# A change to a kernel

A Trainium2 kernel in raw Bass. Each change is traced through the code before it is run; then its result is given, and at the end why.

## The inputs

From the reference program:

~~~python
D_MODEL = 1024
BATCH = 1
SEQ = 512
DEPTH = 1
DEC_BATCH = 8
DEC_SEQ = 4
PAST_LEN = 1024
PAGE_SIZE = 128
HEAD_DIM = 64
NSA_WIDTH = 3 * D_MODEL // 4
NSA_HEADS = NSA_WIDTH // HEAD_DIM
NSA_GROUPS = 2
NSA_HPG = NSA_HEADS // NSA_GROUPS
CMP_LEN = 32
CMP_STRIDE = 16
CMP_HID = 64
SLC_BLOCK = 64
N_SELECT = 16
WINDOW = 512
Q_BLOCK = 64
FORCE_SCORE = 1e4
RWKV_WIDTH = 3 * D_MODEL // 4
RWKV_HEAD_DIM = 64
RWKV_HEADS = RWKV_WIDTH // RWKV_HEAD_DIM
DECAY_LORA = 64
ICL_LORA = 64
GATE_LORA = 128
RWKV_SPLITS = (RWKV_WIDTH, RWKV_WIDTH, RWKV_WIDTH, DECAY_LORA, ICL_LORA, GATE_LORA)
RWKV_PROJ = 3 * RWKV_WIDTH + DECAY_LORA + ICL_LORA + GATE_LORA
GN_EPS = 64e-5
MEM_TOKENS = 256
MEM_HEADS = 4
MEM_WIDTH = D_MODEL // 2
MEM_HEAD_DIM = MEM_WIDTH // MEM_HEADS
N_BRANCHES = 3
D_FF = ((-(-8 * D_MODEL // 3) + 255) // 256) * 256
NSA_KV_COLS = 3 * 2 * NSA_GROUPS * HEAD_DIM
RMS_EPS = 1e-6
kernel_name = 'nsa_rwkv7_memory_hybrid_step'
~~~

The reference program's inputs, by name, type and shape:

~~~text
x_prompt: float32 [1, 512, 1024]
x_sample: float32 [8, 4, 1024]
cache_cmp_k: float32 [1, 80, 128, 2, 64]
cache_cmp_v: float32 [1, 80, 128, 2, 64]
cache_slc_k: float32 [1, 80, 128, 2, 64]
cache_slc_v: float32 [1, 80, 128, 2, 64]
cache_win_k: float32 [1, 8, 512, 2, 64]
cache_win_v: float32 [1, 8, 512, 2, 64]
state_rwkv_shift: float32 [1, 8, 2560]
state_rwkv_wkv: float32 [1, 8, 12, 64, 64]
cache_mem_k: float32 [1, 8, 256, 4, 128]
cache_mem_v: float32 [1, 8, 256, 4, 128]
page_table: int32 [8, 8]
mem_prompt: float32 [1, 256, 1024]
attn_norm: float32 [1, 1024]
w_in: float32 [1, 1024, 7716]
cmp_pe_k: float32 [1, 32, 64]
cmp_w1_k: float32 [1, 2048, 64]
cmp_b1_k: float32 [1, 64]
cmp_w2_k: float32 [1, 64, 64]
cmp_pe_v: float32 [1, 32, 64]
cmp_w1_v: float32 [1, 2048, 64]
cmp_b1_v: float32 [1, 64]
cmp_w2_v: float32 [1, 64, 64]
rwkv_mu: float32 [1, 2560]
rwkv_w0: float32 [1, 768]
rwkv_w2: float32 [1, 64, 768]
rwkv_a0: float32 [1, 768]
rwkv_a2: float32 [1, 64, 768]
rwkv_g2: float32 [1, 128, 768]
rwkv_kk: float32 [1, 768]
rwkv_ka: float32 [1, 768]
rwkv_rk: float32 [1, 12, 64]
rwkv_ln_g: float32 [1, 768]
rwkv_ln_b: float32 [1, 768]
mem_norm: float32 [1, 1024]
w_mem_kv: float32 [1, 1024, 1024]
w_o_nsa: float32 [1, 768, 1024]
w_o_rwkv: float32 [1, 768, 1024]
w_o_mem: float32 [1, 512, 1024]
w_out: float32 [1, 1024, 1024]
ffn_norm: float32 [1, 1024]
w_gate: float32 [1, 1024, 2816]
w_up: float32 [1, 1024, 2816]
w_down: float32 [1, 2816, 1024]
final_norm: float32 [1024]
~~~

## The kernel

This version passes the check below. Parts that the changes do not touch are left out, as marked.

~~~python
import numpy as np
from contextlib import ExitStack
import concourse.bass as bass
from concourse import mybir
F32 = mybir.dt.float32
I32 = mybir.dt.int32
BF16 = mybir.dt.bfloat16
ALU = mybir.AluOpType
ACT = mybir.ActivationFunctionType
AX = mybir.AxisListType.X
P = 128
D = 1024
# ... lines 13 to 20 left out
MEM_H, MEM_T = 4, 256
PAST, PAGE = 1024, 128
NPG = PAST // PAGE
N_PHYS = NB * NPG * 5 // 4
WIN = 512
# ... lines 26 to 37 left out
T_Q, T_KV, T_MQ, N_IN = 0, 6, 12, 16
# ... lines 39 to 54 left out
def _segments():
    at = 0
    for name, n in (("ident", P), ("causal", P), ("cmpmask", QT * NC_P), ("cmp01", QT * NC_P),
# ... lines 58 to 61 left out
        SEG[name] = (at, at + n)
        at += n
    return at
N_CONST = _segments()
def constants():
    c = np.zeros((P, N_CONST), np.float32)
    def put(name, a):
# ... lines 69 to 71 left out
        assert a.shape[1] == hi - lo, (name, a.shape)
# ... lines 73 to 117 left out
def layout(i):
    f = lambda n: np.asarray(i[n])
    w = f("w_in")[0]
    at = np.cumsum([0, 768, 768, 36, 2560, 512, 3072])
    wq, wkv, wgn, wr, wmq, wmg = (w[:, a:b] for a, b in zip(at[:-1], at[1:]))
# ... lines 123 to 151 left out
    return {
# ... lines 153 to 159 left out
        "page_table": f("page_table").reshape(1, NB * NPG),
        "win_kT": f("cache_win_k")[0].reshape(NB, WIN, P).transpose(0, 2, 1),
        "win_v": f("cache_win_v")[0].reshape(NB, WIN, P),
        "mem_kT": f("cache_mem_k")[0].transpose(0, 3, 2, 1),
        "mem_v": f("cache_mem_v")[0].reshape(NB, MEM_T, MEM_H * P),
# ... lines 165 to 190 left out
def results(r):
# ... lines 192 to 198 left out
    mkv = r["mem_kv"].reshape(1, 1, MEM_T, 2, MEM_H, P)
# ... lines 200 to 211 left out
        self.engine, self.sem, self.n = engine, sem, 0
    def __call__(self, instruction):
        instruction.then_inc(self.sem, 1)
        self.n += 1
        self.engine.wait_ge(self.sem, self.n)
def program(nc, A):
    with ExitStack() as ctx:
        def sb(name, shape, dt=F32):
            return ctx.enter_context(nc.sbuf_tensor("sb_" + name, shape, dt))
        def sem(name):
            return ctx.enter_context(nc.semaphore(name))
        acc = [ctx.enter_context(nc.psum_tensor(f"acc{n}", [P, 2, 512], F32)) for n in range(4)]
        cst = sb("cst", [P, N_CONST])
        vec = sb("vec", [P, N_VEC])
        wgn = sb("wgn", [P, KT, 36])
        ring = sb("ring", [P, RING, D])
        onsaT = sb("onsaT", [P, HPG, T])
        omemT = sb("omemT", [P, MEM_H, T])
        gates_tm = sb("gates_tm", [P, QT + 1, 36])
        gates_s = sb("gates_s", [P, TS])
        stat = sb("stat", [P, 24])
        page_ids = sb("page_ids", [1, NB * NPG], I32)
        work = sb("work", [P, KT * T + 35200])
        at = [0]
        def region(start, *shape):
            if start is None:
                start = at[0]
            n = int(np.prod(shape))
            at[0] = start + n
            assert at[0] <= 35200, at[0]
            ap = work[:, KT * T + start:KT * T + start + n]
            names = "abcd"[:len(shape)]
            if len(shape) == 1:
                return ap
            return ap.rearrange(f"p ({' '.join(names)}) -> p {' '.join(names)}",
                                **dict(zip(names[1:], shape[1:])))
        def const(name, rows=P):
            lo, hi = SEG[name]
            return cst[0:rows, lo:hi]
        def v(name, k, n=1):
            return vec[:, VEC[name] + k:VEC[name] + k + n]
        ident = const("ident")
        LO, HI = slice(0, HALF_T), slice(HALF_T, T)
        hT = region(-KT * T, KT, T)
        qT = region(0, 6, T)
        kvT = region(None, 6, T)
        mqT = region(None, 4, T)
        in_all = region(0, N_IN, T)
        att0 = at[0]
        v_tm = region(None, 2, QT + 1, P)
        smp0 = at[0]
        mkT = region(None, MEM_H, MEM_T)
        mem_tm = region(None, 2, D)
        PROB_AT = at[0]
        bf_ident = region(PROB_AT + 2 * T, P // 2).bitcast(BF16)
# ... lines 267 to 274 stand in the diff
        b1 = region(None, 1)
        w2 = region(None, HD)
        att1 = at[0]
        hid = region(att1, NG, TS)
        kcT = region(None, TS)
        vc = region(None, P)
        c_shift = region(None, NG, HPG, NC_P)
        c_prob = region(None, HPG, NG, 32)
        c_probT = region(None, HPG // 2, P)
        moved_at = at[0]
        assert at[0] <= att1 + 3390
        om = omemT[:].rearrange("p h t -> p (h t)")
# ... lines 287 to 292 stand in the diff
        k_apart = region(-KT * T, 2, 4096)[:, :, 0:3 * NPG * P].rearrange("p b (n k c) -> p b n k c", k=3, c=P)
        k_pages = [region(smp1, 2, NPG, 3, P), k_apart]
        K_BUF, KEYS_IN = (0, 0, 1, 0), (2 * (NPG + 1) * 16, 4 * (NPG + 1) * 16, 2 * (NPG + 2) * 16, (5 * NPG + 4) * 16)
        spare = smp1 + 7168 + 2 * CMP // 2 * P
        k_win = [region(smp1 + 6144, 2, WIN)] * 2 + [region(spare + n * 2 * WIN, 2, WIN) for n in range(2)]
        v_slc = [ring[:, 0:4, :].rearrange("p b (n c) -> p b n c", c=P), region(smp0, 4, NPG, P)]
        v_win = [[ring[:, 4, b * WIN:(b + 1) * WIN].rearrange("p (n c) -> p n c", c=P) for b in range(2)]
                 + [region(3072 - KT * T + b * WIN, WIN // P, P) for b in range(2)],
                 [region(smp0 + 4096 + b * WIN, WIN // P, P) for b in range(4)]]
        hid_s = region(smp0 + 6144, NG, 2, NC_S)
        kc_s = region(None, 2, NC_S)
        assert at[0] <= smp1
        vc_s = region(T_CK * T, NB, P)
        assert at[0] <= T_SK * T
        sprobT = region(None, NG, 14, P)
        o_rows = region(None, 2, 6, HD)
        assert at[0] <= att0
        W0, WN0, C0 = 0, WIN, WIN + 2 * TS
        N0, S0, S_END = C0 + NC_S, C0 + NC_S + TS, C0 + NC_S + TS + PAST
        assert att1 + 3390 == att1 + NG * S_END
        scores = region(att1, 2, NG, S_END)
        score1 = att1 + NG * S_END
        A_CONV, A_SMALL, A_VC, A_KC = 0, P + 1, 2 * P, 2 * P
        IMP_AT, DVE_OUT = ((1, 0), (2, 1)), (0, 1, 2, 4, 5)
        segment = lambda name, n: cst[:, SEG[name][0]:SEG[name][0] + n]
        q_rows = cst[:, SEG["reset"][0] + 6 * TS:SEG["reset"][0] + 6 * TS + NB * 32].rearrange("p (b n) -> p b n", b=NB)
        new_k = segment("reset", 2 * TS).rearrange("p (k t) -> p k t", k=2)
        new_mq = cst[:, SEG["reset"][0] + 2 * TS:SEG["reset"][0] + 6 * TS].rearrange("p (h t) -> p h t", h=MEM_H)
        grep = segment("gram_p", 3 * HPG * TS).rearrange("p (n t) -> p n t", t=TS)
        imp = wgn[:].rearrange("p k c -> p (k c)")[:, 0:NG * 130].rearrange("p (g n) -> p g n", g=NG)
        o_gated = [o_rows[:, h].rearrange("p a b -> p (a b)")[:, 0:288].rearrange("p (s x) -> p s x", s=3) for h in range(2)]
        mem_at = [-KT * T + b * D for b in (0, 1, 2, 4, 5)] + [smp1 + b * D for b in (7, 8, 9, 10, 0, 1, 2, 3, 4, 5, 6)]
        mem_k = [[region(a, MEM_H, MEM_T) for a in mem_at[8 * h:8 * h + 4]] for h in range(2)]
        mem_v = [[region(a, 2, MEM_H * P) for a in mem_at[8 * h + 4:8 * h + 8]] for h in range(2)]
        mem_q = region(2048, 2, 4, MEM_H, 32)
        mem_p = region(score1 - 2048, 2, MEM_T)
        mem_pT = region(None, 2, 2, P)
        mem_o = region(None, 2, MEM_H * P)
        rwT = region(0, N_RW, T)
        rT, kT, vT = rwT[:, R_R:R_R + PAIRS], rwT[:, R_K:R_K + PAIRS], rwT[:, R_V:R_V + PAIRS]
        zT = region(None, PAIRS, T)
        R_BT = at[0]
        bT = region(None, PAIRS, T)
        bonusT = region(None, PAIRS, T)
        scan0 = at[0]
        kkT = region(scan0, PAIRS, T)
        tmp = region(None, 10, T)
        lw_w = region(None, 6 * P)
        shift9 = region(None, 20, NB)
        shift_now = region(None, 20, 1 + NB)
        mu1 = region(None, N_RW)
        ka1 = region(None, PAIRS)
        at_memT = at[0]
        gd_sig = region(32800, T)
        lw_g = region(None, 6 * P)
        assert at[0] == 34112
# ... lines 349 to 353 left out
        assert at[0] <= 32800
# ... lines 355 to 357 left out
        assert at[0] <= scan0 + PAIRS * T
# ... lines 359 to 364 left out
        assert at[0] <= scan0 + 16 * T
# ... lines 366 to 368 left out
        assert at[0] <= scan0 + PAIRS * T
# ... lines 370 to 373 left out
        assert at[0] <= smp1
        h_moved = [region(moved_at, 2, KT // 2, HALF_T), region(32800, KT // 2, HALF_T)]
        gn_slot = [const("reset"), region(32192, T)]
        assert moved_at + 2 * KT // 2 * HALF_T <= 32192 and at[0] <= 32800
# ... lines 378 to 393 left out
        S = region(None, PAIRS, C)
        w_s = region(None, PAIRS, C)
        assert at[0] <= 32800
        S_s = region(R_V * T, NB, PAIRS, C)
        S_out = region(scan0, PAIRS, NB, C)
        assert at[0] <= smp1 + 7168
# ... lines 400 to 403 left out
        at[0] += P
        assert at[0] <= att0
        yT = region(smp0, PAIRS, T)
        G = 3 * T
        assert at[0] + 2 * G <= smp1
        SIG_AT = (at[0], at[0] + G, score1, score1 + G, -KT * T, -KT * T + G, smp1, smp1 + G)
        SIG_GROUP = (0, 1, 2, 2, 3, 3, 4, 4)
        sig = [region(a, 3, T) for a in SIG_AT]
        assert SIG_AT[5] + G <= 4 * D - KT * T and SIG_AT[6] + G <= smp1 + 3 * D and SIG_AT[3] + G <= 35200
# ... lines 413 to 421 left out
        assert at[0] <= smp0 + KT * T
        m_sums = region(SIG_AT[0], 3, KT // 2, HALF_T)
        assert at[0] <= SIG_AT[1] + G
        n_sums = region(smp1 + 3264, 3, HPG // 2, HALF_T)
        kept_m = region(None, 2, 2, HALF_T)
        assert at[0] <= smp1 + 7 * D
# ... lines 428 to 458 left out
        spilled, sig_in = [sem("spilled0"), sem("spilled1")], [sem(f"sig_in{n}") for n in range(5)]
# ... lines 460 to 463 left out
        k_in, v_in, mk_in, mv_in = map(two, ("k_in", "v_in", "mk_in", "mv_in"))
# ... lines 465 to 467 left out
        sq_done, v_late = sem("sq_done"), sem("v_late")
# ... lines 469 to 471 left out
        ms_norm, ms_ft = sem("ms_norm"), sem("ms_ft")
        last_keys_in, LAST_KEYS = sig_in[SIG_GROUP[-1]], 16 * NPG
# ... lines 474 to 476 left out
        cs_mm, cs_shift, cs_exp, cs_prob, cs_turn, cs_copied, cs_out, cs_o = map(
            sem, ("cs_mm", "cs_shift", "cs_exp", "cs_prob", "cs_turn", "cs_copied", "cs_out", "cs_o"))
# ... lines 479 to 497 left out
        x_at = [*x_in[0:2], *mk_in, *mv_in, v_late, out_stored]
# ... lines 499 to 514 left out
        N_FILL = N_IN + 3 * KT
# ... lines 516 to 547 left out
        assert PLANNED[0] == STEPS7
# ... lines 549 to 572 left out
        def _(sp):
            def load(n, s, wait=None):
                if wait is not None:
                    sp.wait_ge(slot_used, wait)
                sp.dma_start(ring[:, s, :], A["w_stream"][n]).then_inc(w_in_slot[s], 16)
            def stream(first, last):
# ... lines 579 to 587 left out
                if rounds > 0:
                    with sp.Fori(n // RING, n // RING + rounds) as i:
                        for s in range(RING):
                            sp.wait_ge(slot_used, (i - 1) * RING + s + 1)
                            sp.dma_start(ring[:, s, :], A["w_stream"][bass.ds(i * RING + s, 1)]
# ... lines 593 to 597 left out
            for k in range(1, KT, 2):
                sp.dma_start(xT[:, k, :], A["x_T"][:, k, :]).then_inc(x_at[k], 16)
            for s in range(1, RING):
                load(s, s)
            stream(RING, S_IN + RING)
            def page(n):
                return sp.value_load(page_ids[0:1, n:n + 1], min_val=0, max_val=N_PHYS - 1)
            def pages_of(p, b):
                return [page((2 * p + b) * NPG + n) for n in range(NPG)]
            def page_keys(p, b, ids, first=0, last=NPG):
                for n in range(first, last):
                    sp.dma_start(k_pages[K_BUF[p]][:, b, n].rearrange("p k c -> p (k c)"),
                                 A["pages"][bass.ds(ids[n], 1), :, 0:3, :].rearrange("a p k c -> p (a k c)"))\
                      .then_inc(k_in[K_BUF[p]], 16)
            def window_keys(p):
                for b in range(2):
                    sp.dma_start(k_win[p][:, b, :], A["win_kT"][2 * p + b]).then_inc(k_in[K_BUF[p] if p < 3 else 1], 16)
            F_APART = 2 * (PAIRS - 1)
            for f in range(N_FILL):
                n = f - N_IN
                to = (qm_out[:, f] if f < T_KV else A["kvT"][f - T_KV] if f < T_MQ else
                      qm_out[:, f - 6] if f < N_IN else gates_out[n // 3, :, n % 3, :])
                if f < F_APART:
                    load(S_IN + f + RING, (S_IN + f) % RING, S_IN + f + 1)
                sp.wait_ge(fill_dve, f // 2 * 3 + (2 if f % 2 else 3))
                if f % 2:
                    sp.wait_ge(fill_act, f // 2 * 4 + 4)
                sp.dma_start(to, filled(f // 2)[:, f % 2, :]).then_inc(spilled[f % 2], 16)
                if f % 2 and f >= F_APART:
                    for x, groups in ((1, 1), (0, 4)):
                        if S_IN + f - x + RING < S_MERGE:
                            sp.wait_ge(fill_mm, 6 * (f // 2 + 1) + groups)
                            load(S_IN + f - x + RING, (S_IN + f - x) % RING, S_IN + f - x + 1)
                if f == N_FILL - 6:
                    sp.wait_ge(consts_in, 48)
                    sp.wait_ge(rows_mm, 1)
                    sp.wait_ge(wkv_stored, 32)
                    ids = pages_of(0, 0), pages_of(0, 1)
                    page_keys(0, 0, ids[0], 0, 5)
                elif f == N_FILL - 5:
                    page_keys(0, 0, ids[0], 5)
                    page_keys(0, 1, ids[1], 0, 2)
                elif f == N_FILL - 4:
                    page_keys(0, 1, ids[1], 2)
                elif f == N_FILL - 3:
                    window_keys(0)
            for n in range(2):
                sp.wait_ge(spilled[n], 16 * N_FILL // 2)
            def memory_keys(h, b):
                sp.dma_start(mem_k[h][b], A["mem_kT"][4 * h + b]).then_inc(mk_in[h], 16)
            def memory_values(h, b):
                sp.dma_start(mem_v[h][b], A["mem_v"][4 * h + b].rearrange("(k p) c -> p k c", p=P)).then_inc(mv_in[h], 16)
            page_keys(2, 0, pages_of(2, 0))
            window_keys(2)
            window_keys(3)
            ids = pages_of(1, 0), pages_of(1, 1)
            sp.wait_ge(ss_mm, 2)
            sp.wait_ge(sw_mm, 1)
# ... lines 656 to 667 stand in the diff
                      .then_inc(v_late, 16)
            late_values(0)
            sp.wait_ge(ss_mm, 4)
            page_keys(3, 0, ids_last[0])
            sp.wait_ge(ss_mm, 6)
            sp.wait_ge(sw_mm, 3)
            for b in range(4):
                memory_keys(0, b)
            memory_values(0, 0)
            sp.wait_ge(k_in[0], KEYS_IN[3])
            late_values(1)
            sp.wait_ge(su_mm, 4)
            for b in range(1, 4):
                memory_values(0, b)
            sp.wait_ge(sw_mm, 4)
            memory_keys(1, 0)
            sp.wait_ge(ss_mm, 8)
            for b in range(1, 4):
                memory_keys(1, b)
            for b in range(4):
                memory_values(1, b)
            sp.wait_ge(so_mm, 2)
            for n in range(S_MERGE, S_OUT):
                if n == S_MERGE + 2:
                    sp.wait_ge(st_mm, 8)
                width = MERGE_KS[MERGE_PLAN[(n - S_MERGE) % len(MERGE_PLAN)][0]] * P
                sp.wait_ge(slot_used, n - RING + 1)
                sp.dma_start(ring[:, n % RING, 0:width], A["w_stream"][n][:, 0:width]).then_inc(w_in_slot[n % RING], 16)
            stream(S_OUT, N_SLOTS)
            for b in range(2):
                for j in range(0, KT, 2):
                    sp.wait_ge(hf_done, KT + b * KT + j + 2)
                    cols = slice(b * HALF_T, (b + 1) * HALF_T)
                    sp.dma_start(A["yT"][:, j:j + 2, cols], x1T[:, j:j + 2, cols]).then_inc(out_stored, 16)
            sp.wait_ge(out_stored, 16 * (KT + 1))
        @block.gpsimd
        def _(pool):
            def fill_sums(u):
                slots = [S_IN + 2 * u + x for x in range(2)]
                a, b = (ring[:, n % RING, :].rearrange("p (k c) -> p k c", c=P) for n in slots)
                s1, s2, s4 = fill_s
                for n in slots:
                    pool.wait_ge(w_in_slot[n % RING], 16 * (n // RING + 1))
                if u:
                    pool.wait_ge(fill_mm, 6 * u - 4)
                pool.tensor_tensor(s1, b[:, 0::2], b[:, 1::2], ALU.add).then_inc(fill_w, 1)
                pool.wait_ge(fill_w, W_FILL + 4 * u + 1)
                pool.tensor_tensor(b[:, 0::2], a[:, 0::2], b[:, 0::2], ALU.subtract).then_inc(fill_w, 1)
                if u:
                    pool.wait_ge(fill_mm, 6 * u - 3)
                pool.tensor_tensor(s2, s1, a[:, 0::2], ALU.subtract).then_inc(fill_w, 1)
                pool.wait_ge(fill_w, W_FILL + 4 * u + 3)
                if u:
                    pool.wait_ge(fill_mm, 6 * u - 2)
# ... lines 722 to 738 left out
            store(pool.dma_start(A["win_v_out"][:, 0:WIN - NQ, :], A["win_v"][:, NQ:WIN, :]))
# ... lines 740 to 785 left out
            for n in range(2):
                pool.wait_ge(spilled[n], 16 * N_IN // 2)
            pool.dma_start(kvT[:, 0:2, 0:TP], A["kvT"][0:2, :, 0:TP].rearrange("n p t -> p n t")).then_inc(kv_in, 16)
            pool.dma_start(kvT[:, 0:2, TP:T], A["cmp_pe"]).then_inc(kv_in, 16)
            pool.dma_start(kvT[:, 2:6], A["kvT"][2:6].rearrange("n p t -> p n t")).then_inc(in_back, 16)
            pool.dma_start(qT, qm_out[:, 0:6]).then_inc(in_back, 16)
            pool.wait_ge(o_mm, NCH + 1)
            for g in range(2):
                pool.dma_start(w1[g * HD:(g + 1) * HD].rearrange("p a c h -> p a (c h)"), A["cmp_w1"]).then_inc(cmp_in, 16)
            pool.dma_start(b1, A["cmp_b1"]).then_inc(cmp_in, 16)
            pool.dma_start(w2, A["cmp_w2"]).then_inc(cmp_in, 16)
            pool.wait_ge(gates_stored, 16)
            for g in range(NG):
                pool.dma_start(grep[g * HD:(g + 1) * HD].rearrange("p n t -> p (n t)"),
                               bc(gate_rows[g * 18:(g + 1) * 18].rearrange("n t -> (n t)"), 0, HD)).then_inc(cmp_in, 16)
            for i in range(PAIRS):
                pool.wait_ge(wkv_sum, i + 1)
                pool.tensor_tensor(S_out[:, i], S_out[:, i], bc(pend[:, i, NCH:], 2, C), ALU.mult).then_inc(wkv_done, 1)
            pool.wait_ge(wkv_done, PAIRS)
            pool.dma_start(A["wkv_s"], S_out).then_inc(wkv_stored, 16)
            pool.dma_start(mqT, qm_out[:, 6:10]).then_inc(in_back, 16)
            fill_sums(LATE)
            pool.wait_ge(wkv_stored, 32)
            for i in range(PAIRS):
                pool.wait_ge(gn_done, i + 1)
                pool.dma_start(rwkv_out[:, i], zT[:, i, :]).then_inc(y_stored, 16)
                if i == PAIRS - 2:
                    fill_sums(MOVED)
            pool.wait_ge(cp_mm, 1)
            pool.dma_start(w1_two.rearrange("p a c h -> p a (c h)"), A["cmp_w1_two"]).then_inc(cmp_in, 16)
            pool.wait_ge(y_stored, 16 * (PAIRS + 1))
            pool.wait_ge(in_back, 48)
            pool.dma_start(mem_tm, A["mem_kv"].rearrange("(n p) d -> p n d", p=P)).then_inc(in_back, 16)
            fill_sums(MOVED + 1)
            pool.wait_ge(rows_done, 3)
            own(pool.memset(q_rows, 0.0))
            pool.tensor_copy(q_rows[:, :, 0:HPG * NQ].rearrange("p b (r q) -> p b r q", q=NQ),
                             qT[:, :, TP:T].rearrange("p r (b q) -> p b r q", q=NQ))
            pool.tensor_copy(new_k, in_all[:, T_SK:T_WK + 1:T_WK - T_SK, TP:T])
            pool.tensor_copy(new_mq, mqT[:, :, TP:T]).then_inc(sq_done, 1)
            fill_sums(MOVED + 2)
            pool.wait_ge(sq_done, 1)
            pool.dma_start(A["win_kT_out"][:, :, WIN - NQ:WIN].rearrange("b p q -> p b q"),
                           new_k[:, 1, :].rearrange("p (b q) -> p b q", q=NQ)).then_inc(wkv_stored, 16)
            for b in range(NB):
                pool.dma_start(A["win_v_out"][b, WIN - NQ:WIN, :], v_tm[b * NQ:(b + 1) * NQ, 1, QT, :])\
                    .then_inc(wkv_stored, 16)
            pool.wait_ge(wkv_stored, 16 * (NB + 3))
            def page(b, n):
                return pool.value_load(page_ids[0:1, b * NPG + n:b * NPG + n + 1], min_val=0, max_val=N_PHYS - 1)
            def last_keys(ids):
                for n in range(NPG):
                    pool.dma_start(k_pages[K_BUF[3]][:, 1, n].rearrange("p k c -> p (k c)"),
                                   A["pages"][bass.ds(ids[n], 1), :, 0:3, :].rearrange("a p k c -> p (a k c)"))\
# ... lines 840 to 847 stand in the diff
                                       A["pages"][bass.ds(at_, 1), :, 3, :].rearrange("a p c -> p (a c)"))\
                            .then_inc(v_in[h], 16)
            pool.wait_ge(consts_in, 48)
            pool.wait_ge(slot_used, S_MERGE)
            values(0, 0, 4)
            ids = [[page(b, n) for n in range(NPG)] for b in (4, NB - 1, 5)]
            pool.wait_ge(ma_done, MA + QT)
            values(1, 0, 1, ids[0])
            pool.wait_ge(ss_mm, 4)
            last_keys(ids[1])
            pool.wait_ge(last_keys_in, LAST_KEYS)
            values(1, 1, 2, ids[2])
            pool.wait_ge(ss_mm, 6)
            own(pool.memset(mem_q, 0.0))
            for h in range(2):
                for n in range(MEM_H):
                    ins = pool.tensor_copy(mem_q[:, h, :, n, n * NQ:(n + 1) * NQ],
                                           new_mq[:, n, h * 16:(h + 1) * 16].rearrange("p (b q) -> p b q", q=NQ))
                ins.then_inc(sq_done, 1)
            for n in range(2):
                pool.wait_ge(spilled[n], 16 * N_FILL // 2)
            def gates(m):
                pool.dma_start(sig[m], gates_out[m]).then_inc(sig_in[SIG_GROUP[m]], 16)
            pool.wait_ge(so_mm, 4)
            gates(0)
            pool.dma_start(yT, rwkv_out).then_inc(y_stored, 16)
            pool.wait_ge(ms_s, MS + 2)
            for m in range(1, 7):
                gates(m)
            pool.wait_ge(ms_pv, MS + 2)
            gates(7)
            pool.wait_ge(mg_part, 8)
            pool.dma_start(x1T, A["x_T"]).then_inc(in_back, 16)
        @block.tensor
        def _(pe):
            def weights(slot, it=None, each=0):
                s, count = slot % RING, 16 * (slot // RING + 1)
                assert each % RING == 0
                pe.wait_ge(w_in_slot[s], count if it is None else it * (16 * each // RING) + count)
                return ring[:, s, :].rearrange("p (k c) -> p k c", k=KT)
            def settle():
                pe.sem_inc(pe_passed, 1)
            def keep_clock(n):
                for _ in range(n):
                    pe.matmul(acc[0][:, 0, 0:P], ones_h, ones_h, start=True, stop=True)
            pe.wait_ge(means, 1)
            keep_clock(20)
            def run(out, w, x):
                n = len(x)
                for q in range(n):
                    mm = pe.matmul(out, w[:, q, :], x[q], start=q == 0, stop=q == n - 1)
                return mm
            def rw_unit(u):
                even, odd = slice(0, KT, 2), slice(1, KT, 2)
                s1, s2, s4 = (w_sums0[:, u % 2, s] for s in range(3))
                w = weights(S_RW + 2 * u)
                if u == 1:
                    pe.wait_ge(hT_ready, 1)
                else:
                    pe.wait_ge(rw_out, 5 * u - 7)
                for q in range(KT // 2):
                    mm = pe.matmul(bank(u, 0), w[:, 2 * q, :], hT[:, 2 * q, LO], start=q == 0, stop=q == KT // 2 - 1)
                    if u == 1 and q == 0:
                        mm.then_inc(slot_used, 1)
                mm.then_inc(rw_mm, 1)
                if u == 1:
                    pe.wait_ge(hT_ready, 2)
                    pe.wait_ge(rw_out, 1)
                else:
                    pe.wait_ge(rw_out, 5 * u - 5)
                run(bank(u, 1), w[:, odd], [hT[:, 2 * q + 1, LO] for q in range(KT // 2)]).then_inc(rw_mm, 1)
                pe.wait_ge(rw_w, 2 * u)
                if u == 1:
                    pe.wait_ge(hT_ready, 3)
                run(bank(u, 2), s4, [hT[:, 2 * q + 1, HI] for q in range(KT // 2)]).then_inc(rw_mm, 1)
                w = weights(S_RW + 2 * u + 1)
                if u == 1:
                    pe.wait_ge(rw_x, X_SUMS + 1)
# ... lines 926 to 1222 left out
            for c in range(NCH + 1):
# ... lines 1224 to 1235 left out
                for l in range(1, levels):
                    after, t1, _ = chunk(c + 1)
# ... lines 1238 to 1370 left out
            for t in range(QT):
# ... lines 1372 to 1390 left out
                if t == QT - 1:
                    pe.wait_ge(in_back, 64)
                    pe.wait_ge(cs_shift, QT)
                    for h in range(MEM_H):
# ... lines 1395 to 1529 left out
            def att_values(u):
# ... lines 1531 to 1535 left out
                for n, (b, k) in enumerate((b, k) for b in bs for k in range(t + 1)):
                    for g in range(NG):
                        mm = pe.matmul(acc[3][g * HD:(g + 1) * HD, r % 2, t * P:(t + 1) * P],
                                       v_tm[:, b, k, g * HD:(g + 1) * HD], probsT[:, u % 2, g, n * P:(n + 1) * P],
# ... lines 1540 to 1542 left out
            def memory_scores(t):
# ... lines 1544 to 1548 left out
                for h in range(MEM_H):
# ... lines 1550 to 1559 left out
                if u == 3:
                    pe.wait_ge(sw_done, 1)
                if N_ATT <= u < N_ATT + 2:
                    memory_scores(u - N_ATT)
                    att_turn(u - 2)
                if u >= 3:
                    att_values(u - 3)
            memory_scores(2)
            for t in range(QT):
                pe.wait_ge(ma_prob, MA + t + 1)
                if t >= 1:
                    pe.wait_ge(ma_copied, MA + 2 * t)
                for x in range(2):
                    for h in (2 * x, 2 * x + 1):
                        for n in range(2):
                            mm = pe.transpose(acc[2][:, x, (h % 2 * 2 + n) * P:(h % 2 * 2 + n + 1) * P],
                                              m_probs[t % 2][:, h, n * P:(n + 1) * P], ident)
                    mm.then_inc(ma_turn, 1)
                if t == 0:
                    memory_scores(3)
                if t >= 2:
                    pe.wait_ge(ma_done, MA + t - 1)
                else:
                    pe.wait_ge(at_o, HPG - 1 + t)
                for x in range(2):
                    pe.wait_ge(ma_copied, MA + 2 * t + x + 1)
                    for h in (2 * x, 2 * x + 1):
                        for n in range(2):
                            mm = pe.matmul(acc[3][:, t % 2, h * P:(h + 1) * P], mem_tm[:, n, TP + h * P:TP + (h + 1) * P],
                                           m_probT[t % 2][:, h * 2 + n, :], start=n == 0, stop=n == 1)
                mm.then_inc(ma_pv, 1)
            for p in range(1, 4):
                sample_pair(p)
            def turn_window(h, g, to):
                for k in range(5):
                    mm = pe.transpose(acc[to][:, k // 4, k % 4 * P:(k % 4 + 1) * P], scores[:, h, g, k * P:(k + 1) * P], ident)
                mm.then_inc(st_mm, 1)
            def turn_pages(h, g, to):
                for k in range(NPG):
                    mm = pe.transpose(acc[to][:, k // 4, k % 4 * P:(k % 4 + 1) * P],
                                      scores[:, h, g, S0 + k * P:S0 + (k + 1) * P], ident)
                mm.then_inc(st_mm, 1)
            def turn_new(h, to):
                for g in range(NG):
                    mm = pe.transpose(acc[to][0:TS, 0, g * P:(g + 1) * P], scores[:, h, g, N0:S0], ident)
                mm.then_inc(st_mm, 1)
            def branch(h, s_, parts, last=True):
                for k, (r, slot, value) in enumerate(parts):
                    for g in range(NG):
                        for b in range(4):
                            rows = slice(b * 32, (b + 1) * 32)
                            mm = pe.matmul(acc[2][rows, h, (s_ * NG + g) * HD:(s_ * NG + g + 1) * HD], sprobT[r, g, slot, rows],
                                           value(b)[r, g * HD:(g + 1) * HD], start=s_ == 0 and g == 0, stop=last and k == len(parts) - 1,
                                           skip_group_check=True)
                return mm
            every_row, new_rows, chunk_part = slice(0, P), slice(0, TS), slice(HD, HD + NC_S)
            def window_values(h):
                pe.wait_ge(v_in[h], (2 if h else 4) * (NPG + 1) * 16)
                if h:
                    pe.wait_ge(v_late, 2 * (NPG + 1) * 16 + 16)
                settle()
                branch(h, 0, [(chunk_part, 4, lambda b: vc_s[:, 4 * h + b, :])])
                branch(h, 2, [(every_row, k, lambda b, k=k: v_win[h][b][:, k, :]) for k in range(2)], False)
            def window_rest(h):
                branch(h, 2, [(every_row, k, lambda b, k=k: v_win[h][b][:, k, :]) for k in range(2, 4)]
                       + [(new_rows, 4, lambda b: v_tm[:, 1, QT, :])]).then_inc(so_mm, 1)
            def page_part(h, first, last):
                return branch(h, 1, [(every_row, 6 + k, lambda b, k=k: v_slc[h][:, b, k, :]) for k in range(first, last)], False)
            def page_values(h):
                settle()
                page_part(h, 0, NPG)
                branch(h, 1, [(new_rows, 5, lambda b: v_tm[:, 0, QT, :])]).then_inc(so_mm, 1)
            def turn_out(h):
                pe.wait_ge(so_done, h + 1)
                for s_ in range(3):
                    mm = pe.transpose(acc[h][:, 0, s_ * P:(s_ + 1) * P],
                                      o_rows[:, h, 2 * s_:2 * s_ + 2, :].rearrange("p g d -> p (g d)"), ident)
                mm.then_inc(sf_mm, 1)
            def memory_rows(h):
                pe.wait_ge(sq_done, h + 2)
                pe.wait_ge(mk_in[h], 80)
                for n in range(MEM_H):
                    for b in range(4):
                        rows = slice(b * 32, (b + 1) * 32)
                        mm = pe.matmul(acc[3][rows, 1 - h, 0:MEM_T], mem_q[:, h, b, n, :], mem_k[h][b][:, n, :],
                                       start=n == 0, stop=n == MEM_H - 1, skip_group_check=True)
                mm.then_inc(ms_s, 1)
            def memory_turn(h):
                pe.wait_ge(ms_exp, MS + h + 1)
                for n in range(2):
                    mm = pe.transpose(acc[3][:, 1 - h, MEM_T + n * P:MEM_T + (n + 1) * P], mem_p[:, h, n * P:(n + 1) * P], ident)
                mm.then_inc(ms_turn, 1)
            def memory_values(h):
                pe.wait_ge(ms_copied, MS_TURNS + h + 1)
                pe.wait_ge(mv_in[h], 80)
                pe.wait_ge(so_done, h + 1)
                settle()
                for n in range(2):
                    for b in range(4):
                        rows = slice(b * 32, (b + 1) * 32)
                        mm = pe.matmul(acc[2][rows, h, :], mem_pT[:, h, n, rows], mem_v[h][b][:, n, :],
                                       start=n == 0, stop=n == 1, skip_group_check=True)
                mm.then_inc(ms_pv, 1)
            def memory_out(h):
                pe.wait_ge(ms_norm, MS_NORM + h + 1)
                pe.wait_ge(ms_copied, MS_TURNS + 2)
                for n in range(MEM_H):
                    mm = pe.transpose(acc[3][:, h, n * P:(n + 1) * P], mem_o[:, h, n * P:(n + 1) * P], ident)
                mm.then_inc(ms_ft, 1)
            pe.wait_ge(sx_exp, 3)
            pe.wait_ge(ss_act, 4)
            turn_window(0, 0, 0)
            pe.wait_ge(sw_done, 4)
            turn_window(0, 1, 3)
            pe.wait_ge(ss_dve, DVE_OUT[4])
            turn_pages(0, 0, 1)
            pe.wait_ge(st_act, 1)
            turn_pages(0, 1, 0)
# ... lines 1678 to 1704 left out
            page_part(1, 0, NPG // 2)
            memory_values(0)
            page_part(1, NPG // 2, NPG)
# ... lines 1708 to 1842 left out
        def _(act):
# ... lines 1844 to 1896 left out
            def evict_seven(u, ph):
                bank_, scale = acc[3][:, (7 * u + ph) % 2, 0:HALF_T], fill_scale(2 * u)
                if ph == 6:
                    act.wait_ge(slot_used, S_IN + 2 * u + 2)
                    if u:
                        act.wait_ge(spilled[1], 16 * u)
                    to = filled(u)[:, 1, LO]
                else:
                    act.wait_ge(fill_mm, 6 * u + ph + 1)
                    if ph == 2:
                        if u:
                            act.wait_ge(spilled[0], 16 * u)
# ... lines 1909 to 2086 left out
                    act.wait_ge(ss_mm, 2 * p + 1)
                    act.activation(scores[r, h, :, S0:S0 + PAST // 2], acc[0][r], ACT.Copy).then_inc(ss_act, 1)
                if p == 0:
                    act.preload_act_table_set("natural_log_exp_and_others")
                    first_pages()
                act.wait_ge(sk_mm, p + 1)
                act.activation(kc_s, acc[2][:, 1, A_KC:A_KC + 2 * NC_S].rearrange("p (b n) -> p b n", b=2), ACT.Copy)\
                   .then_inc(sk_done, 1)
                act.activation(vc_s[HD:HD + NC_S, 2 * p:2 * p + 2, :].rearrange("p b c -> p (b c)"),
                               acc[2][HD:HD + NC_S, 0, A_VC:A_VC + 2 * P], ACT.Copy).then_inc(sk_done, 1)
                if p:
                    first_pages()
                    window_evict(p)
            def window_evict(p):
                h, r = p // 2, slice(p % 2 * HD, p % 2 * HD + HD)
                act.wait_ge(sw_mm, p + 1)
                act.activation(scores[r, h, :, W0:WN0], acc[3][r], ACT.Copy).then_inc(sw_done, 1)
            act.wait_ge(cs_out, QT)
            act.activation(small[:, 95:96], stat[:, 21:22], ACT.Gelu_apprx_tanh)
            pair_evict(0)
            def att_exp(u):
                r, t, bs = ATT_UNITS[u]
                w, nb, c = (t + 1) * P, len(bs), 16 * (u % 2)
                act.wait_ge(at_max, u + 1)
                if u >= 3:
                    act.wait_ge(at_turn, u - 2)
                for g in range(NG):
                    for n in range(nb):
                        at_, keys = c + g * nb + n, slice(n * w, (n + 1) * w)
                        ins = act.activation(probs[u % 3][:, g, keys], acc[u % 2][:, g, keys], ACT.Exp,
                                             bias=small[:, at_:at_ + 1], accum_out=small[:, at_ + 4:at_ + 5])
                ins.then_inc(at_exp, 1)
            def att_copy(u):
                r, t, bs = ATT_UNITS[u]
                n = len(bs) * (t + 1) * P
                act.wait_ge(at_turn, u + 1)
                if u >= 2:
                    act.wait_ge(at_pv, u - 1)
                act.activation(probsT[:, u % 2, :, 0:n], acc[2][:, :, 0:n], ACT.Copy).then_inc(at_copied, 1)
            def memory_exp(t):
                act.wait_ge(ma_max, MA + t + 1)
                if t >= 2:
                    act.wait_ge(ma_turn, MA + 2 * (t - 1))
                d = 32 + 12 * (t % 2)
                for h in range(MEM_H):
                    ins = act.activation(m_probs[t % 2][:, h, :],
                                         acc[t % 2][:, h // 2, h % 2 * MEM_T:(h % 2 + 1) * MEM_T], ACT.Exp,
                                         bias=small[:, d + h:d + h + 1], accum_out=small[:, d + 4 + h:d + 5 + h])
                ins.then_inc(ma_exp, 1)
            att_exp(0)
            window_evict(0)
            for u in range(1, N_ATT + 2):
                if u >= 2:
                    att_copy(u - 2)
# ... lines 2141 to 2148 stand in the diff
                    act.wait_ge(ma_pv, MA + t - 1)
                for x in range(2):
                    act.wait_ge(ma_turn, MA + 2 * t + x + 1)
                    act.activation(m_probT[t % 2][:, 4 * x:4 * x + 4].rearrange("p a c -> p (a c)"), acc[2][:, x, :], ACT.Copy)\
                       .then_inc(ma_copied, 1)
            def memory_out(t):
                act.wait_ge(ma_pv, MA + t + 1)
                act.activation(omemT[:, :, t * P:(t + 1) * P], acc[3][:, t % 2, :].rearrange("p (h t) -> p h t", h=MEM_H),
                               ACT.Copy).then_inc(ma_done, 1)
            memory_exp(1)
            memory_copy(0)
            memory_exp(2)
            memory_out(0)
            memory_copy(1)
            memory_exp(3)
            memory_copy(2)
            memory_out(1)
            memory_copy(3)
            memory_out(2)
            memory_out(3)
            def branch_exp(h, x, c0, c1):
                act.wait_ge(sx_max, 3 * h + x + 1)
                for g in range(NG):
                    at_ = 16 * h + 2 * x + g
                    ins = act.activation(scores[:, h, g, c0:c1], scores[:, h, g, c0:c1], ACT.Exp,
                                         bias=small[:, at_:at_ + 1], accum_out=small[:, at_ + 8:at_ + 9])
                ins.then_inc(sx_exp, 1)
            def window_turned(n, g, frm):
                act.wait_ge(st_mm, n)
                act.activation(sprobT[:, g, 0:5, :].rearrange("p a c -> p (a c)"),
                               acc[frm][:].rearrange("p a c -> p (a c)")[:, 0:5 * P], ACT.Copy).then_inc(st_act, 1)
            def pages_turned(n, g, frm):
                act.wait_ge(st_mm, n)
                act.activation(sprobT[:, g, 6:14, :].rearrange("p a c -> p (a c)"), acc[frm][:].rearrange("p a c -> p (a c)"),
                               ACT.Copy).then_inc(st_act, 1)
            def new_turned(n, frm):
                act.wait_ge(st_mm, n)
                act.activation(sprobT[0:TS, :, 5, :], acc[frm][0:TS, 0, 0:2 * P].rearrange("p (g c) -> p g c", g=NG), ACT.Copy)\
                   .then_inc(st_act, 1)
            pair_evict(1)
            branch_exp(0, 0, C0, C0 + NC_S)
            branch_exp(0, 1, W0, WN0 + TS)
            pair_evict(2)
            branch_exp(0, 2, N0, S_END)
            pair_evict(3)
            window_turned(1, 0, 0)
            branch_exp(1, 0, C0, C0 + NC_S)
            window_turned(2, 1, 3)
            branch_exp(1, 1, W0, WN0 + TS)
            pages_turned(3, 0, 1)
            pages_turned(4, 1, 0)
            new_turned(5, 3)
            act.wait_ge(so_mm, 1)
            window_turned(6, 0, 0)
# ... lines 2203 to 2289 left out
        def _(dve):
# ... lines 2291 to 2408 left out
            def join_seven(u, ph):
# ... lines 2410 to 2414 left out
                if u and ph > 3:
                    dve.wait_ge(spilled[tile], 16 * u)
# ... lines 2417 to 2531 left out
            for c in range(NCH + 1):
# ... lines 2533 to 2542 left out
                for l in range(1, levels):
                    after, kind1, _ = chunk(c + 1)
# ... lines 2545 to 2623 left out
            for n in range(2):
                dve.wait_ge(spilled[n], 16 * LATE)
# ... lines 2626 to 2821 left out
            for h in range(2):
                dve.wait_ge(ms_ft, MS_FT + h + 1)
                for n in range(MEM_H):
# ... lines 2825 to 3055 left out
~~~

## The check

Each version is built for the chip and then run in the instruction-level simulator with its race detector on. The run must end, and the outputs must be finite and agree with the reference within bounds. A version can fail by a data race, a semaphore race, a deadlock, NaN or inf, wrong values, a read of memory that it has not written, or a refusal by the build. The simulator fills memory that was never written with NaN and refuses most reads of bytes that still belong to an earlier tile.

## Change 1, to the kernel above

~~~diff
--- before.py
+++ after.py
@@ -267,8 +267,6 @@
         bf_causal = region(None, P // 2).bitcast(BF16)
         bf_cmp = region(None, QT * NC_P // 2).bitcast(BF16)
         late_at = at[0]
-        m_probT = [region(None, MEM_H * 2, P) for _ in range(2)]
-        assert at[0] <= 16800
         smp1 = 16800
         w1_two = region(smp1 + 7168, 2, CMP // 2, P)
         w1 = region(smp1 + 7168, 2, CMP, P)
@@ -287,6 +285,7 @@
         assert 2 * 2 * TP <= MEM_H * T
         probs = [om[:, n * 2 * TP:(n + 1) * 2 * TP].rearrange("p (g k) -> p g k", g=2) for n in range(2)] + [region(PROB_AT, 2, TP)]
         probsT = region(att1 + 3390, 2, 2, TP)
+        m_probT = [probsT[:, n].rearrange("p g (a c) -> p (g a) c", c=P) for n in range(2)]
         m_probs = [region(None, MEM_H, MEM_T), region(PROB_AT, MEM_H, MEM_T)]
         small = sb("small", [P, 96])
         pre_bias = small[:, 94:95]
@@ -656,12 +655,14 @@
             page_keys(1, 0, ids[0])
             page_keys(1, 1, ids[1])
             window_keys(1)
+            sp.dma_start(v_win[1][1], A["win_v"][5].rearrange("(k p) c -> p k c", p=P)).then_inc(v_in[1], 16)
+            for b in range(2):
+                sp.dma_start(v_win[1][2 + b], A["win_v"][6 + b].rearrange("(k p) c -> p k c", p=P)).then_inc(v_late, 16)
             ids, ids_last = pages_of(2, 1), (pages_of(3, 0), pages_of(3, 1))
             sp.wait_ge(sq_done, 1)
             sp.wait_ge(ma_done, MA + QT)
             page_keys(2, 1, ids)
             def late_values(b):
-                sp.dma_start(v_win[1][2 + b], A["win_v"][6 + b].rearrange("(k p) c -> p k c", p=P)).then_inc(v_late, 16)
                 for n in range(NPG):
                     sp.dma_start(v_slc[1][:, 2 + b, n, :],
                                  A["pages"][bass.ds(ids_last[b][n], 1), :, 3, :].rearrange("a p c -> p (a c)"))\
@@ -840,8 +841,9 @@
                         .then_inc(last_keys_in, 16)
             def values(h, first, last, ids=None):
                 for b in range(first, last):
-                    pool.dma_start(v_win[h][b], A["win_v"][4 * h + b].rearrange("(k p) c -> p k c", p=P))\
-                        .then_inc(v_in[h], 16)
+                    if (h, b) != (1, 1):
+                        pool.dma_start(v_win[h][b], A["win_v"][4 * h + b].rearrange("(k p) c -> p k c", p=P))\
+                            .then_inc(v_in[h], 16)
                     for n in range(NPG):
                         at_ = ids[n] if ids else page(4 * h + b, n)
                         pool.dma_start(v_slc[h][:, b, n, :],
@@ -2141,8 +2143,6 @@
                 if u < N_ATT:
                     att_exp(u)
                 if u == N_ATT:
-                    for n in range(2):
-                        act.wait_ge(spilled[n], 16 * N_FILL // 2)
                     memory_exp(0)
             def memory_copy(t):
                 if t >= 2:
~~~

### Trace

1. Hunks in order.
   - `m_probT` loses its own region after `late_at`, with its assert.
   - `m_probT` becomes two views of `probsT`.
   - SP issues `v_win[1][1]` on `v_in[1]` and `v_win[1][2]`, `v_win[1][3]` on `v_late` right after `window_keys(1)`. The window load leaves `late_values`.
   - Pool's `values` skips the window load for (1, 1).
   - ACT drops its `spilled` waits before `memory_exp(0)`.

2. Addresses, with T=544, TP=512 and KT*T=4352. `att0`=8704, `v_tm` ends at 9984=`smp0`, `mkT` at 11008, and `mem_tm` at 13056=`PROB_AT`. `bf_ident` starts at 14144. With about 32 compressed columns per tile, `bf_cmp` ends at 14336=`late_at`. Old `m_probT` was 14336..16384. `smp1` is the literal 16800 and later regions start from it explicitly, so the removed allocation shifts nothing printed. `S_END`=1695 gives the offset 3390. With CMP=16, which the end bound demands, `att1`=28129 and `probsT` is 31519..33567.

3. View shape. `probsT[:, n]` is [128, 2, 512]; "p g (a c) -> p (g a) c" with c=128 gives [128, 8, 128], 1024 contiguous columns. ACT's `4 * x:4 * x + 4` slice flattens to 512, matching `acc[2][:, x, :]`. Dim 0 remains the partition. `m_probs[0]` still follows `probsT`, at 33567..34591, since a rearrange does not move `at[0]`.

4. Can `memory_copy(0)` overwrite `probsT` before PE has read it? It waits `ma_turn` at MA+1. PE issues those transposes after the loop containing `att_values(u - 3)` and after `memory_scores(2)`. The Trainium skill's TensorE page says matmuls complete in program order, so the increment covers the last attention read of both slots. ACT's own `att_copy` writes were read by PE in that chain.

5. Trips of `memory_copy`: t=0 and 1 fill slots 0 and 1. t=2 waits `ma_pv` at MA+1, the read of slot 0 by t=0. t=3 waits MA+2. PE reads each half after `ma_copied` at MA+2t+x+1. This closes.

6. Does another writer reach 31519..33567? `scores[:, 1]` covers 31519..34909. Printed writes are `pair_evict(2)` and `pair_evict(3)` on ACT, after `memory_out(3)` waited `ma_pv` at MA+4. DVE's share of the page scores hangs on `ss_mm` from `sample_pair(2)`, which PE issues after the last value product. DVE's lines are left out. `h_moved` overlaps `probsT`, but attention already wrote `probsT` before this point.

7. Early windows. `v_win[1][1]` is 14592..15104, [2] is 15104..15616, [3] is 15616..16128; `hid_s` starts at 16128. `bf_*` ends at 14336, and `m_probs[1]` and `probs[2]` end at 14080. `v_win[1][0]`, 14080..14592, does overlap `bf_ident`, and it stays behind Pool's `ma_done` wait. The old overlap with `m_probT` is gone.

8. Could a late fill tile still be there? SP waits both `spilled` semaphores at 16*N_FILL//2 before any pair-2 key, hence before the new loads. The DMA page's full-count rule makes those reads finished. Fill sums feed matmuls that precede those spills.

9. What did ACT's removed wait protect? `m_probT` at `late_at` is the natural overlap with a fill tile. Remaining writes are `m_probs[0]` and `m_probs[1]`, at 33567..34591 and 13056..14080. An early fill tile could occupy 34112..35200, since `assert at[0] == 34112` leaves exactly 2T. DVE's wait for `16 * LATE` suggests the tile changes place at LATE. The definition of `filled` is left out, so this remains the open point; a tile still at 34112 would race with `memory_exp(0)`.

10. Counts on `v_in[1]`: Pool gives 9 for b=0 and 8 for b=1, SP gives 1: 18*16=288, equal to PE's `2 * (NPG + 1) * 16`. Two queues share it, but the printed wait needs the full total.

11. Counts on `v_late`: 16 from x, two windows, then 8+8 pages: 16+288=304, the value waited. The x wait at 16 lies far before the spills, so the earlier increments cannot satisfy it wrongly.

12. Deadlock: the new DMAs add no wait and precede `sp.wait_ge(sq_done, 1)`. ACT has fewer waits. Operands are SBUF and DRAM in the same shapes as before.

13. The riskiest new access is ACT's `m_probs[0]` write without the spill wait; printed evidence points to the late fill tile being elsewhere. The reuse of `probsT` closes by `ma_turn`, and the window loads by `spilled`. The forecast is a pass, with a data race as the residual.

Verdict before the run: it passes the check (chance of passing: 83 in 100).

### Result

The version failed with a data race.

~~~text
RaceCondition: Single-core race (core 0)
WRITE(sb_work) without proper synchronization with prior op READ(sb_work) that updates spilled0 to 320, but this WRITE only waited on spilled0 >= 304. Both are SDMA packets (numbered per (queue, engine) ring, over the whole run, in the order their producers registered them): prior is packets on HWDGE queue of SP (qSPDynamicHW) engines 0,1,2,3,4,5,6,7,8,9,10,11,12,13,14,15 (#128 on engine 0); current is packets on SWDGE queue 0 (qPoolDynamic) engines 0,1,2,3,4,5,6,7,8,9,10,11,12,13,14,15 (#79 on engine 0): different DMA queues, and nothing but a waited semaphore orders packets across queues. Re [cut]
Prior Instruction I-548 :  SP DMACopy wait:S[ms_norm]>=60 out=[dt.float32@branch_gates_set+1462816:[[1632, 128], [1, 544]]] in=[dt.float32@sb_work_set+18686:[[39552, 128], [1, 544]]] queue=qSPDynamicHW mode=Copy oob_is_err=True cce_op=AluOpType.bypass single_packet=False ant_dge_precooked=True  update:S[spilled0]+=16
Current Instruction I-2606 :  PL DMACopy wait:S[cs_o]>=8 out=[dt.float32@sb_work_set+18432:[[39552, 128], [128, 4], [1, 128]]] in=[dt.float32@win_v_set+262144:[[128, 128], [16384, 4], [1, 128]]] queue=qPoolDynamic mode=Copy oob_is_err=True cce_op=AluOpType.bypass single_packet=False ant_dge_precooked=False  update:S[v_in1]+=16
~~~

## Trying a fix

The prior line reads 544 columns from 18686, which is region column 14334, and updates `spilled0` to 320, the last even spill. The current line is Pool's `v_win[1][0]` load from 18432, region 14080..14592, so they share 14334..14592. The write had reached only 304. Part of the message is cut. Pool waits `ma_done` before `values(1, 0, 1, ids[0])`; that chain held the full spill count through ACT's two `spilled` waits before `memory_exp(0)`, which change 1 removed. Steps 7 and 9 missed this. A repair can order that load after both final spills. SP's own early window loads already wait for them. Waiting in Pool suits the only printed writer left uncovered and keeps ACT's wait removed; Pool's later wait before `gates` comes too late.

~~~diff
--- before.py
+++ after.py
@@ -855,4 +855,6 @@
             ids = [[page(b, n) for n in range(NPG)] for b in (4, NB - 1, 5)]
             pool.wait_ge(ma_done, MA + QT)
+            for n in range(2):
+                pool.wait_ge(spilled[n], 16 * N_FILL // 2)
             values(1, 0, 1, ids[0])
             pool.wait_ge(ss_mm, 4)
~~~

Pool now waits for 320 on both spill semaphores before `v_win[1][0]` is written, so every late-tile read has finished. No count or address changes. SP reaches those spills without needing this Pool load, and before the change the same spills already preceded `ma_done`, so a new deadlock is unlikely. The residual risk is a left-out writer that also relied on ACT's removed wait, or on old `m_probT` being apart from `probsT`. Chance of passing: 85 in 100.

The patched version stopped with an error in the simulator.

~~~text
RuntimeError: Attempt to update semaphore #203 v_in1 in software dma but it must start at 0 and instead its value is 16
~~~

### A second try, on top of the first

The race report is gone and an error that the first fault hid now shows. The message names `v_in1`: the first software DMA that increments a semaphore must find it at 0, but the value is 16. SP's `v_win[1][1]` load, which change 1 put on `v_in[1]`, supplies that 16 before Pool's first `values(1, 0, 1, ids[0])` DMA increments the same semaphore. Step 10 checked only the total. A repair must leave `v_in[1]` to Pool. `v_late` already counts SP's other early windows, so it takes this one too. Pool then supplies 9+8=17 increments, or 272; `v_late` reaches 16+48+256=320. Both PE waits in `window_values` must follow; waiting for 288 on `v_in[1]` would never end.

~~~diff
--- before.py
+++ after.py
@@ -656,5 +656,5 @@
             page_keys(1, 1, ids[1])
             window_keys(1)
-            sp.dma_start(v_win[1][1], A["win_v"][5].rearrange("(k p) c -> p k c", p=P)).then_inc(v_in[1], 16)
+            sp.dma_start(v_win[1][1], A["win_v"][5].rearrange("(k p) c -> p k c", p=P)).then_inc(v_late, 16)
             for b in range(2):
                 sp.dma_start(v_win[1][2 + b], A["win_v"][6 + b].rearrange("(k p) c -> p k c", p=P)).then_inc(v_late, 16)
@@ -1619,7 +1619,7 @@
             every_row, new_rows, chunk_part = slice(0, P), slice(0, TS), slice(HD, HD + NC_S)
             def window_values(h):
-                pe.wait_ge(v_in[h], (2 if h else 4) * (NPG + 1) * 16)
+                pe.wait_ge(v_in[h], (2 * NPG + 1 if h else 4 * (NPG + 1)) * 16)
                 if h:
-                    pe.wait_ge(v_late, 2 * (NPG + 1) * 16 + 16)
+                    pe.wait_ge(v_late, 2 * (NPG + 1) * 16 + 32)
                 settle()
                 branch(h, 0, [(chunk_part, 4, lambda b: vc_s[:, 4 * h + b, :])])
~~~

Pool's first increment of `v_in[1]` now finds 0, since no printed SP DMA touches it. PE waits for the full totals, 272 and 320, so all three early windows and every page are covered before `window_values(1)` reads. The new risk is a left-out wait that uses the old totals, which would deadlock or run early. A left-out writer that relied on ACT's removed wait could also still race. Neither has a printed sign. Chance of passing: 87 in 100.

The patched version passed the check.

The run confirms the patched version as a whole: the race is gone and the simulator accepts `v_in[1]`. It was not run on a chip. The two patches together cure both faults. They give up only counting SP's window on `v_in[1]`; the load of `v_win[1][0]` again follows the last spills, as it did before change 1. Pool's printed `spilled` waits after the `mem_q` copies are now redundant.

## Why change 1 failed

The DMA page of the Trainium skill orders DMAs across queues by a waited completion semaphore. Before the change, the full counts reached Pool through in-order ACT and `ma_done`. A chip lacks the removed order too, so window values could reach `gates_out`; how often is not run.

The same page asks for a dedicated semaphore that is 0 at its first DMA use; the refused version broke this for Pool on `v_in[1]`.

The trace in hindsight. Step 7 stopped short. The load of `v_win[1][0]` does stay behind Pool's `ma_done` wait, but the step did not ask whether that wait still carried the spill order, while Pool's own `spilled` waits stood after the `mem_q` copies.

Step 8 proved order for SP's new loads only. Step 9 saw that `late_at` fits a fill tile but asked only about ACT's direct writes, and step 13 then chose `m_probs[0]`, which the race report does not name. Step 13's claim that `spilled` closes the window loads does not hold for Pool's `v_win[1][0]`. The definition of `filled` is left out, yet the removed wait and the name `late_at` pointed to that tile.

Step 2 is off by two: `CMP_LEN` 32 and `CMP_STRIDE` 16 over 512 give 31 windows, so `late_at` is 14334, not 14336; step 7 repeats the number. Step 6's list of printed writers leaves out `branch_exp(1, ...)` and the `gates` loads at `score1`, which come later and do no harm.

The sums of steps 10 and 11 hold for change 1. Step 10 saw that two queues share `v_in[1]` and asked only whether the total was reached, not who increments it first; the simulator refused that sharing once the race was gone.

To carry over. When a semaphore wait is removed, follow that engine's later increments to the other engines that wait on them, and check that each access there that relied on the removed wait still has an order. When a DMA moves to another queue, check the value that its semaphore holds at the first software DMA that increments it, as well as the total.
